# A change to a kernel

A Trainium2 kernel in Tile. Each change is traced through the code before it is run; then its result is given, and at the end why.

## The inputs

From the reference program:

~~~python
D_MODEL = 1024
BATCH = 1
SEQ = 256
DEPTH = 2
GRID_W = 64
NA_HEADS = 4
NA_HEAD_DIM = 64
NA_KH = 8
NA_KW = 16
NA_QB = 16
MLA_HEADS = 4
MLA_Q_LORA = 256
MLA_KV_LORA = 128
MLA_NOPE = 64
MLA_ROPE = 32
MLA_V = 64
GQA_HEADS = 8
GQA_KV_HEADS = 2
GQA_HEAD_DIM = 64
N_BRANCHES = 3
FFN_HIDDEN = -(-8 * D_MODEL // (3 * 256)) * 256
Q_BLOCK = 128
ROPE_THETA = 10000.0
AXIAL_THETA = 10000.0
NORM_EPS = 1e-6
N_MOD = 6
kernel_name = "hybrid_na_mla_gqa_encoder"
_drawn_inputs = setup_inputs
def setup_inputs(seed: int = 0) -> dict:
    key = jax.random.key(seed)
    ks = jax.random.split(key, 24)
    f32 = jnp.float32
    def w(k, shape, fan_in):
        return jax.random.normal(k, shape, f32) * fan_in ** -0.5
    def gain(k, shape):
        return 1.0 + 0.02 * jax.random.normal(k, shape, f32)
    L, D = DEPTH, D_MODEL
    return {
        "x": jax.random.normal(ks[0], (BATCH, SEQ, D), f32),
        "c": jax.random.normal(ks[1], (BATCH, D), f32),
        "ada_w": w(ks[2], (L, D, N_MOD * D), D),
        "ada_b": 0.02 * jax.random.normal(ks[3], (L, N_MOD * D), f32),
        "norm_mix_g": gain(ks[4], (L, D)),
        "norm_ffn_g": gain(ks[5], (L, D)),
        "w_in": w(ks[6], (L, D, _in_cols()), D),
        "na_rpb": 0.1 * jax.random.normal(ks[7], (L, NA_HEADS, 2 * NA_KH - 1, 2 * NA_KW - 1), f32),
        "mla_q_norm_g": gain(ks[8], (L, MLA_Q_LORA)),
        "mla_kv_norm_g": gain(ks[9], (L, MLA_KV_LORA)),
        "mla_w_uq": w(ks[10], (L, MLA_Q_LORA, MLA_HEADS * (MLA_NOPE + MLA_ROPE)), MLA_Q_LORA),
        "mla_w_ukv": w(ks[11], (L, MLA_KV_LORA, MLA_HEADS * (MLA_NOPE + MLA_V)), MLA_KV_LORA),
        "gqa_q_norm_g": gain(ks[12], (L, GQA_HEAD_DIM)),
        "gqa_k_norm_g": gain(ks[13], (L, GQA_HEAD_DIM)),
        "w_br_na": w(ks[14], (L, NA_HEADS * NA_HEAD_DIM, D), NA_HEADS * NA_HEAD_DIM),
        "w_br_mla": w(ks[15], (L, MLA_HEADS * MLA_V, D), MLA_HEADS * MLA_V),
        "w_br_gqa": w(ks[16], (L, GQA_HEADS * GQA_HEAD_DIM, D), GQA_HEADS * GQA_HEAD_DIM),
        "w_out": w(ks[17], (L, D, D), D),
        "ffn_w_gate_up": w(ks[18], (L, D, 2 * FFN_HIDDEN), D),
        "ffn_w_down": w(ks[19], (L, FFN_HIDDEN, D), FFN_HIDDEN),
        "final_norm_g": gain(ks[20], (D,)),
    }
def setup_inputs(seed=0):
    import zlib
    import numpy as np
    out = dict(_drawn_inputs(seed))
    spreads = {}
    factors = {'norm_mix_g': 6.47,
     'norm_ffn_g': 3.02,
     'na_rpb': 4.574,
     'mla_q_norm_g': 8.0,
     'mla_kv_norm_g': 8.0,
     'gqa_q_norm_g': 8.0,
     'gqa_k_norm_g': 8.0,
     'final_norm_g': 2.969}
    for name, (base, spread) in spreads.items():
        noise = np.random.default_rng([zlib.crc32(name.encode()), seed]).standard_normal(out[name].shape)
        drawn = base * np.exp(spread * noise) if base else spread * noise
        out[name] = __import__('jax').numpy.asarray(drawn.astype(out[name].dtype))
    for name, factor in factors.items():
        out[name] = (out[name] * factor).astype(out[name].dtype)
    return out
~~~

## The kernel

This version passes the check below. Parts that the changes do not touch are left out, as marked.

~~~python
from contextlib import ExitStack
import numpy as np
import concourse.bass as bass
import concourse.tile as tile
from concourse import mybir
from concourse._compat import with_exitstack
F32 = mybir.dt.float32
F32R = mybir.dt.float32r
AF = mybir.ActivationFunctionType
ALU = mybir.AluOpType
AX = mybir.AxisListType
P = 128
L = 2
S = 256
D = 1024
NT = S // P
KC = D // P
W = 64
EPS = 1e-6
NEG = -3.0e38
FF = 2816
FFC = FF // P
LAG = 4
DC = 9
DEF = 8
DH = 10
DM = 4
SD = 2
DO = 2
DG = 4
DN = 4
@with_exitstack
def encoder_kernel(ctx: ExitStack, tc: tile.TileContext, x, consts, cols, rows, ada_b, rpb, ada_w, w_in,
                   w_uq, w_ukv, w_na, w_mla, w_gqa, w_out, w_gu, w_dn, fng, out):
    nc = tc.nc
    cpool = ctx.enter_context(tc.tile_pool(name="cpool", bufs=1))
    act = ctx.enter_context(tc.tile_pool(name="act", bufs=2))
    rawp = ctx.enter_context(tc.tile_pool(name="rawp", bufs=5))
    spl = ctx.enter_context(tc.tile_pool(name="spl", bufs=7))
    s4p = ctx.enter_context(tc.tile_pool(name="s4p", bufs=12))
    s2p = ctx.enter_context(tc.tile_pool(name="s2p", bufs=2))
    tmp = ctx.enter_context(tc.tile_pool(name="tmp", bufs=6))
    ppl = ctx.enter_context(tc.tile_pool(name="ppl", bufs=5))
    modp = ctx.enter_context(tc.tile_pool(name="modp", bufs=2))
    smp = ctx.enter_context(tc.tile_pool(name="smp", bufs=4))
    psmm = ctx.enter_context(tc.tile_pool(name="psmm", bufs=4, space=bass.MemoryType.PSUM))
    pstp = ctx.enter_context(tc.tile_pool(name="pstp", bufs=3, space=bass.MemoryType.PSUM))
    pso = ctx.enter_context(tc.tile_pool(name="pso", bufs=1, space=bass.MemoryType.PSUM))
    uid = [0]
    def nm(s):
        uid[0] += 1
        return f"{s}_{uid[0]}"
    def t4(shape, dtype=F32):
        return s4p.tile(shape, dtype, tag="s4", name=nm("s4"))
    def t2(shape, dtype=F32):
        return tmp.tile(shape, dtype, tag="tm", name=nm("tm"))
    def sm(n):
        return smp.tile([P, n], F32, tag=f"sm{n}", name=nm("sm"))
    def tpb():
        return pstp.tile([P, 512], F32, tag="tp", name=nm("tp"))
    x_sb = cpool.tile([P, NT, D], F32, name="x_sb")
    NCOL = cols.shape[1]
    cols_sb = cpool.tile([P, NCOL], F32, name="cols_sb")
    nc.sync.dma_start(cols_sb, cols)
    NCON = consts.shape[1]
    con = cpool.tile([P, NCON], F32, name="con")
    nc.sync.dma_start(con, consts)
    o = 0
    axC = con[:, o:o + 128].rearrange("p (t d) -> p t d", t=NT); o += 128
    axS = con[:, o:o + 128].rearrange("p (t d) -> p t d", t=NT); o += 128
    mlC = con[:, o:o + 64].rearrange("p (t d) -> p t d", t=NT); o += 64
    mlS = con[:, o:o + 64].rearrange("p (t d) -> p t d", t=NT); o += 64
    mask = con[:, o:o + 64]; o += 64
    ident = con[:, o:o + P]; o += P
    ones = cpool.tile([P, 1], F32, name="ones")
    nc.vector.memset(ones, 1.0)
    onesr = cpool.tile([P, P], F32R, name="onesr")
    nc.vector.tensor_copy(onesr, ones.to_broadcast([P, P]))
    nhalf = cpool.tile([P, 8], F32, name="nhalf")
    nc.vector.memset(nhalf, -0.5)
    sc = cpool.tile([P, KC], F32, name="sc")
    nc.scalar.activation(sc, cols_sb[:, 0:KC], AF.Silu)
    def colp(l, kind, j0, n):
        base = KC + l * 64 + {"b": 0, "gm": 48, "gf": 56}[kind]
        return cols_sb[:, base + j0: base + j0 + n]
    def rstd_of(ms, n):
        r = sm(n)
        nc.gpsimd.tensor_tensor(out=r, in0=ms, in1=nhalf[:, 0:n], op=ALU.pow)
        return r
    mods = {}
    def col_mod(l, m, j0, n, acc):
        if (l, m) not in mods:
            mods[(l, m)] = modp.tile([P, KC], F32, tag=f"c{m}", name=nm("cm"))
        dst = mods[(l, m)][:, j0:j0 + n]
        ps = tpb()
        pv = ps.rearrange("p (j q) -> p j q", j=4)
        for j in range(n):
            nc.tensor.transpose(pv[:, j, :], acc[:, j * P:(j + 1) * P], ident)
        red = sm(4)[:, 0:n]
        nc.vector.tensor_reduce(out=red, in_=pv[:, 0:n, :], op=ALU.add, axis=AX.X)
        bcol = colp(l, "b", m * KC + j0, n)
        if m in (1, 4):
            r2 = sm(4)[:, 0:n]
            nc.vector.tensor_tensor(out=r2, in0=red, in1=bcol, op=ALU.add)
            g = colp(l, "gm" if m == 1 else "gf", j0, n)
            nc.vector.scalar_tensor_tensor(out=dst, in0=r2, scalar=1.0, in1=g, op0=ALU.add, op1=ALU.mult)
        else:
            nc.vector.tensor_tensor(out=dst, in0=red, in1=bcol, op=ALU.add)
    def ada_acc(acc, raw, kc0, nk):
        for j in range(nk):
            kc = kc0 + j
            if kc == 0:
                nc.vector.tensor_scalar_mul(acc, raw[:, j, :], sc[:, 0:1])
            else:
                nc.vector.scalar_tensor_tensor(out=acc, in0=raw[:, j, :], scalar=sc[:, kc:kc + 1], in1=acc,
                                               op0=ALU.mult, op1=ALU.add)
    def ada_quarter_load(l, m, q, u):
        c0 = m * D + q * 256
        raw = t4([P, 4, 256])
        nc.sync.dma_start(raw, ada_w[l, u * 512:(u + 1) * 512, c0:c0 + 256].rearrange("(k p) n -> p k n", p=P))
        return raw
    def ada_quarter_dve(l, ms, q, raws):
        accs = {m: modp.tile([P, 512], F32, tag="acc", name=nm("acc"))[:, 0:256] for m in ms}
        for kc in range(KC):
            for m in ms:
                ada_acc(accs[m], raws[(m, kc // 4)][:, kc % 4:kc % 4 + 1, :], kc, 1)
        for m in ms:
            col_mod(l, m, q * 2, 2, accs[m])
    def ada_quarter_pe(l, m, q, raws):
        if (l, m) not in mods:
            mods[(l, m)] = modp.tile([P, KC], F32, tag=f"c{m}", name=nm("cm"))
        ps = tpb()
        for kc in range(KC):
            nc.tensor.matmul(ps[0:1, 0:256], sc[:, kc:kc + 1], raws[(m, kc // 4)][:, kc % 4, :], start=(kc == 0),
# ... lines 135 to 142 left out
    def ada_units(l, m, hf, row):
        st = {}
        def unit(u):
            def go():
                if u == 0:
                    st["acc"] = modp.tile([P, 512], F32, tag="acc", name=nm("acc"))
                raw = rawp.tile([P, 2, 512], F32, tag="raw", name=nm("raw"))
                c0 = m * D + hf * 512
                nc.sync.dma_start(raw, ada_w[l, u * 256:(u + 1) * 256, c0:c0 + 512].rearrange("(k p) n -> p k n", p=P))
                ada_acc(st["acc"], raw, 2 * u, 2)
                if u == 3:
                    fin()
            return go
        def fin():
# ... lines 157 to 160 left out
            if hf == 0:
                mods[(l, m)] = modp.tile([P, D], F32, tag="G", name=nm("G"), bufs=1)
# ... lines 163 to 166 left out
            split_to(ah, al, acc)
            def b_():
                ps = tpb()
                nc.tensor.matmul(ps, onesr, ah, start=True, stop=False)
                nc.tensor.matmul(ps, onesr, al, start=False, stop=True)
                nc.vector.tensor_tensor(out=mods[(l, m)][:, hf * 512:(hf + 1) * 512], in0=ps, in1=bb, op=ALU.add)
            later(DG, b_)
        return [unit(u) for u in range(4)]
    def act_tiles():
        return (act.tile([P, KC, S], F32R, tag="hi", name=nm("hi")),
                act.tile([P, KC, S], F32R, tag="lo", name=nm("lo")))
    def split_to(hi_ap, lo_ap, src):
        nc.scalar.copy(hi_ap, src)
        nc.vector.tensor_tensor(out=lo_ap, in0=src, in1=hi_ap.bitcast(F32), op=ALU.subtract)
    def sumsq(t, hf, ss):
        junk = t2([P, 512])
        nc.scalar.activation(junk, x_sb[:, t, hf * 512:(hf + 1) * 512], AF.Square, scale=1.0 / 32.0,
                             accum_out=ss[:, hf:hf + 1])
    def x_rstd(t, ss):
        ms = sm(1)
        nc.gpsimd.tensor_scalar(out=ms, in0=ss[:, 0:1], scalar1=ss[:, 1:2], scalar2=EPS, op0=ALU.add, op1=ALU.add)
        return rstd_of(ms, 1)
    def x_scaled(t, r, hf):
        xs = t2([P, 512])
        nc.vector.tensor_scalar_mul(xs, x_sb[:, t, hf * 512:(hf + 1) * 512], r)
        return xs
    def transposed(xs):
        ps = tpb()
        pv = ps.rearrange("p (j q) -> p j q", j=4)
        for j in range(4):
            nc.tensor.transpose(pv[:, j, :], xs[:, j * P:(j + 1) * P], ident)
        return pv
    def modulate(t, kc0, n, xT, A, B, hT):
        full = t2([P, 512])
        fv = full.rearrange("p (j q) -> p j q", j=4)
        for j in range(n + 1):
            if j < n:
                kc = kc0 + j
                nc.scalar.activation(fv[:, j, :], xT[:, j, :], AF.Identity, scale=A[:, kc:kc + 1], bias=B[:, kc:kc + 1])
            if j >= 1:
                kc = kc0 + j - 1
                split_to(hT[0][:, kc, t * P:(t + 1) * P], hT[1][:, kc, t * P:(t + 1) * P], fv[:, j - 1, :])
    def norm(t, ss, A, B, hT):
        r = x_rstd(t, ss)
        xs = [x_scaled(t, r, hf) for hf in range(2)]
        def b_():
            for hf in range(2):
                modulate(t, hf * 4, 4, transposed(xs[hf]), A, B, hT)
        later(DN, b_)
    items = []
    state = {}
    def add(srcs, nk, n, mm, post=None, pre=()):
        items.append(dict(srcs=srcs, nk=nk, n=n, mm=mm, post=post, pre=list(pre)))
        return items[-1]
    def load_split(it):
        nk, n = it["nk"], it["n"]
        raw = rawp.tile([P, 2, 512], F32, tag="raw", name=nm("raw"))
        c = 0
        for src in it["srcs"]:
# ... lines 226 to 231 left out
        hi = spl.tile([P, 2, 512], F32R, tag="whi", name=nm("whi"))
        lo = spl.tile([P, 2, 512], F32R, tag="wlo", name=nm("wlo"))
        split_to(hi[:, 0:nk, 0:n], lo[:, 0:nk, 0:n], raw[:, 0:nk, 0:n])
        it["w"] = (hi, lo)
    def group(units_src, nkc, n, lhs, post, kc0=0, pres=None):
        ps = {}
        nu = (nkc + 1) // 2
        for u in range(nu):
            nk = min(2, nkc - 2 * u)
            def mm(t, it, u=u, nk=nk):
                if u == 0:
                    ps[t] = psmm.tile([P, 512], F32, tag="mm", name=nm("mm"))
                if it.get("native"):
                    for j in range(nk):
                        kc = 2 * u + j
                        nc.tensor.matmul(ps[t][:, 0:n], state["hF"][kc // 4][:, kc % 4, t * P:(t + 1) * P],
                                         it["w"][:, j, 0:n], start=(kc == 0), stop=(kc == nkc - 1))
                    return
                hi, lo = it["w"]
                for j in range(nk):
                    kc = 2 * u + j
                    first, last = kc == 0, kc == nkc - 1
                    nc.tensor.matmul(ps[t][:, 0:n], lhs(t, 0, kc), hi[:, j, 0:n], start=first, stop=False)
                    nc.tensor.matmul(ps[t][:, 0:n], lhs(t, 0, kc), lo[:, j, 0:n], start=False, stop=False)
                    nc.tensor.matmul(ps[t][:, 0:n], lhs(t, 1, kc), hi[:, j, 0:n], start=False, stop=last)
            pf = None
            if u == nu - 1:
                pf = lambda t: post(t, ps[t])
            add(units_src(u), nk, n, mm, pf)
    def lhs_of(T, off=0):
        return lambda t, part, kc: T[part][:, off + kc, t * P:(t + 1) * P]
    def kslice(w2d, c0, n):
        return lambda u: [w2d[u * 256:(u + 1) * 256, c0:c0 + n]]
    side = {}
    flush = set()
    cur = [0]
    deferred = []
    def later(k, fn):
        deferred.append((cur[0] + k, fn))
    def run_due(now):
        due = [f for d, f in deferred if d <= now]
        deferred[:] = [(d, f) for d, f in deferred if d > now]
        for f in due:
            f()
    def at(i, fn):
        side.setdefault(i, []).append(fn)
    ssn = {}
    def new_ss(key):
        ssn[key] = {t: smp.tile([P, 2], F32, tag="ss", name=nm("ss")) for t in range(NT)}
        return ssn[key]
    def layer(l):
        st = state.setdefault(l, {})
        if "hT" not in st:
            st["hT"] = None
        i0 = len(items)
        def params():
            rw = cpool.tile([P, 512], F32, tag="rw", name=nm("rw"))
            nc.sync.dma_start(rw, rows[l].partition_broadcast(P))
            st["rw"] = rw
            for nme, g0 in (("q", 384), ("k", 448)):
                gC = cpool.tile([P, NT, 64], F32, tag=f"gC{nme}", name=nm("gC"))
                gS = cpool.tile([P, NT, 64], F32, tag=f"gS{nme}", name=nm("gS"))
                g = rw[:, g0:g0 + 64]
                nc.gpsimd.tensor_tensor(out=gC, in0=axC, in1=g.unsqueeze(1).to_broadcast([P, NT, 64]), op=ALU.mult)
                gSv = gS.rearrange("p t (a b i) -> p t a b i", a=2, b=2)
                axv = axS.rearrange("p t (a b i) -> p t a b i", a=2, b=2)
                gv = g.rearrange("p (a b i) -> p a b i", a=2, b=2)
                for t in range(NT):
                    for b in range(2):
                        nc.gpsimd.tensor_tensor(out=gSv[:, t, :, b, :], in0=axv[:, t, :, b, :], in1=gv[:, :, 1 - b, :],
                                                op=ALU.mult)
                st["gC" + nme], st["gS" + nme] = gC, gS
            st["kpe"] = cpool.tile([P, NT, 32], F32, tag="kpe", name=nm("kpe"))
            st["rq"] = cpool.tile([P, NT, 8], F32, tag="rq", name=nm("rq"))
        def na_bias():
            st["bias"] = []
            for t in range(NT):
                hk = t4([P, 16, W])
                for r in range(2):
                    base = rpb[l, 2 * t + r]
                    src = bass.AP(tensor=base.tensor, offset=base.offset, ap=[[1, W], [127, 16], [1, W]])
                    nc.sync.dma_start(hk[r * W:(r + 1) * W], src)
                b = t4([P, 16, W])
                rev = bass.AP(tensor=hk.tensor, offset=hk.offset + W - 1, ap=[list(hk.ap[0]), [W, 16], [-1, W]])
                for h in range(4):
                    nc.gpsimd.tensor_tensor(out=b[:, 4 * h:4 * h + 4, :], in0=rev[:, 4 * h:4 * h + 4, :],
                                            in1=mask.unsqueeze(1).to_broadcast([P, 4, W]), op=ALU.add)
                st["bias"].append(b)
        def lazy(key, shape):
            if key not in st:
                st[key] = t4(shape)
            return st[key]
        win = w_in[l]
        def post_g1(t, ps):
            c = t2([P, 416])
            nc.scalar.copy(c, ps[:, 0:416])
            junk = t2([P, 512])
            s = sm(2)
            nc.scalar.activation(junk[:, 0:256], c[:, 0:256], AF.Square, scale=1.0 / 16.0, accum_out=s[:, 0:1])
            nc.scalar.activation(junk[:, 256:384], c[:, 256:384], AF.Square, scale=float(128.0 ** -0.5),
                                 accum_out=s[:, 1:2])
            ms = sm(2)
            nc.vector.tensor_scalar_add(ms, s, EPS)
            r = rstd_of(ms, 2)
            rw = st["rw"]
            cn = t2([P, 384])
            nc.vector.scalar_tensor_tensor(out=cn[:, 0:256], in0=c[:, 0:256], scalar=r[:, 0:1], in1=rw[:, 0:256],
                                           op0=ALU.mult, op1=ALU.mult)
            nc.vector.scalar_tensor_tensor(out=cn[:, 256:384], in0=c[:, 256:384], scalar=r[:, 1:2], in1=rw[:, 256:384],
                                           op0=ALU.mult, op1=ALU.mult)
            def b_():
                tpt = tpb()
                tv = tpt.rearrange("p (j q) -> p j q", j=4)
                for j in range(3):
                    nc.tensor.transpose(tv[:, j, :], cn[:, j * P:(j + 1) * P], ident)
                cT = t4([P, 2, 3, P], F32R)
                st.setdefault("cT", {})[t] = cT
                split_to(cT[:, 0], cT[:, 1], tv[:, 0:3, :])
                kr = c[:, 384:416]
                kpe = st["kpe"][:, t, :]
                a = sm(32)
                nc.gpsimd.tensor_tensor(out=a, in0=kr, in1=mlC[:, t, :], op=ALU.mult)
                b = sm(32)
                for h in range(2):
                    nc.gpsimd.tensor_tensor(out=b[:, h * 16:(h + 1) * 16], in0=kr[:, (1 - h) * 16:(2 - h) * 16],
                                            in1=mlS[:, t, h * 16:(h + 1) * 16], op=ALU.mult)
                nc.gpsimd.tensor_tensor(out=kpe, in0=a, in1=b, op=ALU.add)
            later(DC, b_)
        def post_ga(t, ps):
            q = t2([P, 512])
            nc.scalar.copy(q, ps)
            def b_():
                tpt = tpb()
                tv = tpt.rearrange("p (j q) -> p j q", j=4)
                for j in range(4):
                    nc.tensor.transpose(tv[:, j, :], q[:, j * P:(j + 1) * P], ident)
                nc.scalar.copy(lazy("qkT", [P, 4, S])[:, :, t * P:(t + 1) * P], tv)
            later(DEF, b_)
        def rope64(dst, tmpv, xin, C, Sg, H):
            xv = xin.rearrange("p (h d) -> p h d", h=H)
            nc.vector.tensor_tensor(out=dst.rearrange("p (h d) -> p h d", h=H), in0=xv,
                                    in1=C.unsqueeze(1).to_broadcast([P, H, 64]), op=ALU.mult)
            x5 = xin.rearrange("p (h a b i) -> p h a b i", h=H, a=2, b=2)
            t5 = tmpv.rearrange("p (h a b i) -> p h a b i", h=H, a=2, b=2)
            s4 = Sg.rearrange("p (a b i) -> p a b i", a=2, b=2)
            for b in range(2):
                nc.vector.tensor_tensor(out=t5[:, :, :, b, :], in0=x5[:, :, :, 1 - b, :],
                                        in1=s4[:, :, b, :].unsqueeze(1).to_broadcast([P, H, 2, 16]), op=ALU.mult)
            nc.vector.tensor_tensor(out=dst, in0=dst, in1=tmpv, op=ALU.add)
        def post_gc(t, ps):
            g = lazy("gcv", [P, NT, 512])[:, t, :]
            nc.scalar.copy(g, ps)
            k = g[:, 256:384]
            junk = t2([P, 512])
            nc.scalar.activation(junk[:, 0:128], k, AF.Square, scale=0.125)
            ssk = sm(2)
            nc.vector.tensor_reduce(out=ssk, in_=junk[:, 0:128].rearrange("p (h d) -> p h d", h=2), op=ALU.add, axis=AX.X)
            ms = sm(2)
            nc.vector.tensor_scalar_add(ms, ssk, EPS)
            r = rstd_of(ms, 2)
            rt = t2([P, 512])
            rope64(rt[:, 0:128], rt[:, 128:256], k, st["gCk"][:, t, :], st["gSk"][:, t, :], 2)
            kd = rt[:, 256:512].rearrange("p (h u d) -> p h u d", h=2, u=2)
            for u in range(2):
                nc.vector.tensor_tensor(out=kd[:, :, u, :], in0=rt[:, 0:128].rearrange("p (h d) -> p h d", h=2),
                                        in1=r.unsqueeze(2).to_broadcast([P, 2, 64]), op=ALU.mult)
            def b_():
                tpt = tpb()
                tv = tpt.rearrange("p (j q) -> p j q", j=4)
                for j in range(2):
                    nc.tensor.transpose(tv[:, j, :], rt[:, 256 + j * P:256 + (j + 1) * P], ident)
                if t == 0:
                    st["kcT"] = s2p.tile([P, 2, S], F32, tag="s2", name=nm("kcT"))
                nc.scalar.copy(st["kcT"][:, :, t * P:(t + 1) * P], tv[:, 0:2, :])
            later(DEF, b_)
        def post_gd(t, ps):
            q = t2([P, 512])
# ... lines 409 to 418 left out
            rope64(rt, a, q, st["gCq"][:, t, :], st["gSq"][:, t, :], 8)
            def b_():
                tpt = tpb()
                tv = tpt.rearrange("p (j q) -> p j q", j=4)
                for j in range(4):
                    nc.tensor.transpose(tv[:, j, :], rt[:, j * P:(j + 1) * P], ident)
                nc.scalar.copy(lazy("qcT", [P, 4, S])[:, :, t * P:(t + 1) * P], tv)
            later(DEF, b_)
        def heads_T(src, dst, t):
            tpt = tpb()
            tv = tpt.rearrange("p (j q) -> p j q", j=4)
            for h in range(4):
                nc.tensor.transpose(tv[0:96, h, :], src[:, h * 96:(h + 1) * 96], ident)
            nc.scalar.copy(dst[0:96, :, t * P:(t + 1) * P], tv[0:96, :, :])
        def post_uq(t, ps):
# ... lines 434 to 437 left out
            a = t2([P, 2, 4, 32])
            nc.vector.tensor_tensor(out=a[:, 0], in0=pe, in1=mlC[:, t, :].unsqueeze(1).to_broadcast([P, 4, 32]),
                                    op=ALU.mult)
            for b in range(2):
                nc.vector.tensor_tensor(out=a[:, 1, :, b * 16:(b + 1) * 16], in0=pe[:, :, (1 - b) * 16:(2 - b) * 16],
                                        in1=mlS[:, t, b * 16:(b + 1) * 16].unsqueeze(1).to_broadcast([P, 4, 16]),
                                        op=ALU.mult)
            nc.vector.tensor_tensor(out=pe, in0=a[:, 0], in1=a[:, 1], op=ALU.add)
            later(DEF, lambda: heads_T(q, lazy("qmT", [P, 4, S]), t))
        def post_ukv(t, ps):
            pv = ps.rearrange("p (h u d) -> p h u d", h=4, u=2)
            if t == 0:
                st["vb"] = s2p.tile([P, NT, 256], F32, tag="s2", name=nm("vb"))
            k = t2([P, 384])
            kv = k.rearrange("p (h d) -> p h d", h=4)
            nc.scalar.copy(st["vb"][:, t, :].rearrange("p (h d) -> p h d", h=4), pv[:, :, 1, :])
            nc.scalar.copy(kv[:, :, 0:64], pv[:, :, 0, :])
            nc.vector.tensor_copy(kv[:, :, 64:96], st["kpe"][:, t, :].unsqueeze(1).to_broadcast([P, 4, 32]))
            later(DEF, lambda: heads_T(k, lazy("kmT", [P, 4, S]), t))
        hlhs = lambda t, part, kc: st["hT"][part][:, kc, t * P:(t + 1) * P]
        clhs = lambda off: (lambda t, part, kc: st["cT"][t][:, part, off + kc, :])
        group(kslice(win, 768, 416), 8, 416, hlhs, post_g1)
        group(kslice(win, 0, 512), 8, 512, hlhs, post_ga)
        iGC = len(items)
        group(lambda u: [win[u * 256:(u + 1) * 256, 512:768], win[u * 256:(u + 1) * 256, 1696:1952]], 8, 512, hlhs,
              post_gc)
        if l == 0:
            a, b = items[i0:i0 + 4], items[i0 + 4:i0 + 8]
            items[i0:i0 + 8] = [v for ab in zip(a, b) for v in ab]
            for v in items[i0:i0 + 8]:
                v["native"] = True
        group(lambda u: [w_uq[l]], 2, 384, clhs(0), post_uq)
        group(lambda u: [w_ukv[l]], 1, 512, clhs(2), post_ukv)
        iGD = len(items)
        group(kslice(win, 1184, 512), 8, 512, hlhs, post_gd)
        iG = len(items)
        st["gate"] = {}
        def post_gate(gi):
            def f(t, ps):
                if t == 0:
                    st["gate"][gi] = t4([P, NT, 512])
                nc.scalar.activation(st["gate"][gi][:, t, :], ps, AF.Tanh, scale=0.5)
            return f
        for gi in range(6):
            group(kslice(win, 1952 + gi * 512, 512), 8, 512, hlhs, post_gate(gi))
        iB = len(items)
        def scores(branch, hs):
            ops = []
            for h in hs:
                if branch == "mla":
                    q = lambda t, h=h: st["qmT"][0:96, h, t * P:(t + 1) * P]
                    k = st["kmT"][0:96, h, :]
                else:
                    rows_ = slice((h % 2) * 64, (h % 2) * 64 + 64)
                    src, kk = ("qkT", st["qkT"][rows_, 2 + h // 2, :]) if branch == "na" else \
                        ("qcT", st["kcT"][rows_, h // 4, :])
                    q = lambda t, h=h, rows_=rows_, src=src: st[src][rows_, h // 2, t * P:(t + 1) * P]
                    k = kk
                sv = tpb().rearrange("p (t k) -> p t k", t=NT)
                ops.append((q, k, sv))
            for t in range(NT):
                for q, k, sv in ops:
                    nc.tensor.matmul(sv[:, t, :], q(t), k, start=True, stop=True)
            return [sv for _, _, sv in ops]
        def softmax(branch, h, sv, d):
            hs = h % 4
            pt = ppl.tile([P, NT, S], F32, tag="pp", name=nm("P"))
            src = sv
            if branch == "na":
                for t in range(NT):
                    nc.vector.scalar_tensor_tensor(
                        out=pt[:, t, :], in0=sv[:, t, :], scalar=0.125,
                        in1=st["bias"][t].rearrange("p (h r) c -> p h (r c)", h=4)[:, h, :],
                        op0=ALU.mult, op1=ALU.add)
                src = pt
            mx = sm(2)
            nc.vector.tensor_reduce(out=mx, in_=src, op=ALU.max, axis=AX.X, negate=True)
            scale = [1.0, 1.0]
            nb = mx
            if branch == "mla":
                scale = [float(96.0 ** -0.5)] * 2
                nb = sm(2)
                nc.vector.tensor_scalar_mul(nb, mx, scale[0])
            elif branch == "gqa":
                scale = [st["rq"][:, t, h:h + 1] for t in range(NT)]
                nb = sm(2)
                nc.vector.tensor_tensor(out=nb, in0=mx, in1=st["rq"][:, :, h], op=ALU.mult)
            if hs == 0:
                st["rs"] = smp.tile([P, NT, 4], F32, tag="rs", name=nm("rs"))
            d["rs"] = st["rs"]
            for t in range(NT):
                nc.scalar.activation(pt[:, t, :], src[:, t, :], AF.Exp, bias=nb[:, t:t + 1], scale=scale[t],
                                     accum_out=d["rs"][:, t, hs:hs + 1])
            d["pt"] = pt
        def attn_heads(branch, heads):
            ds = {h: {} for h in heads}
            def s1():
                for h, sv in zip(heads, scores(branch, heads)):
                    softmax(branch, h, sv, ds[h])
            def s2(h):
                d = ds[h]
                tp_ = tpb()
                tv = tp_.rearrange("p (k q) -> p k q", k=NT)
                for k in range(NT):
                    for t in range(NT):
                        nc.tensor.transpose(tv[:, k, t * P:(t + 1) * P], d["pt"][:, t, k * P:(k + 1) * P], ident)
                ptT = ppl.tile([P, NT, S], F32, tag="pp", name=nm("PT"))
                if h % 2 == 0:
                    nc.vector.tensor_copy(ptT, tv)
                else:
                    nc.scalar.copy(ptT, tv)
                d["ptT"] = ptT
            def s3(h):
                d = ds[h]
                hs = h % 4
                ptT = d["ptT"]
                if hs == 0:
                    st["o"] = pso.tile([P, 512], F32, tag="o", name=nm("o"))
                ov = st["o"].rearrange("p (t h d) -> p t h d", t=NT, h=4)
                for t in range(NT):
                    for k in range(NT):
                        if branch == "na":
                            v = st["gcv"][:, k, h * 64:(h + 1) * 64]
                        elif branch == "mla":
                            v = st["vb"][:, k, h * 64:(h + 1) * 64]
                        else:
                            v = st["gcv"][:, k, 384 + (h // 4) * 64:384 + (h // 4 + 1) * 64]
                        nc.tensor.matmul(ov[:, t, hs, :], ptT[:, k, t * P:(t + 1) * P], v, start=(k == 0),
                                         stop=(k == NT - 1))
                if hs == 3:
                    rc = smp.tile([P, NT, 4], F32, tag="rc", name=nm("rc"))
                    nc.vector.reciprocal(rc, d["rs"])
                    on = t2([P, 512])
                    nv = on.rearrange("p (t h d) -> p t h d", t=NT, h=4)
                    nc.vector.tensor_tensor(out=nv, in0=ov, in1=rc.unsqueeze(3).to_broadcast([P, NT, 4, 64]), op=ALU.mult)
                    if st.get("oT") is None:
                        st["oT"] = act_tiles()
                    def b_():
                        tp2 = tpb()
                        t2v = tp2.rearrange("p (j q) -> p j q", j=2)
                        for j in range(2):
                            for t in range(NT):
                                nc.tensor.transpose(t2v[:, j, t * P:(t + 1) * P],
                                                    on[:, t * 256 + j * P:t * 256 + (j + 1) * P], ident)
                        c0 = {"na": 0, "mla": 2, "gqa": 4 + 2 * (h // 4)}[branch]
                        split_to(st["oT"][0][:, c0:c0 + 2, :], st["oT"][1][:, c0:c0 + 2, :], t2v)
                    later(DO, b_)
            return [(s1 if i == 0 else None, lambda h=h: s2(h), lambda h=h: s3(h)) for i, h in enumerate(heads)]
        tasks = []
        for h in range(0, 4, 2):
            tasks += attn_heads("na", (h, h + 1))
        for h in range(4):
            tasks += attn_heads("mla", (h,))
        for h in range(0, 8, 2):
            tasks += attn_heads("gqa", (h, h + 1))
        s = iG
        span = (iB - 2) - s
        seq = []
        for i in range(len(tasks) + 2):
            for stage in range(3):
                if 0 <= i - stage < len(tasks):
                    seq.append(tasks[i - stage][stage])
        for i, f in enumerate(seq):
            if f is not None:
                at(s + (i * span) // len(seq), f)
        flush.add(i0)
        at(i0, params)
        at(i0 + 8, na_bias)
        st["m"] = {}
        def post_br(bi, cg):
            def f(t, ps):
                g = st["gate"][bi * 2 + cg][:, t, :]
                if bi == 0:
                    m = t2([P, 512])
                    st["m"][t] = m
                    nc.vector.scalar_tensor_tensor(out=m, in0=g, scalar=1.0, in1=ps, op0=ALU.add, op1=ALU.mult)
                    return
                m = st["m"][t]
                y = t2([P, 512])
                nc.vector.scalar_tensor_tensor(out=y, in0=g, scalar=1.0, in1=ps, op0=ALU.add, op1=ALU.mult)
                nc.gpsimd.tensor_tensor(out=m, in0=m, in1=y, op=ALU.add)
                if bi == 2:
                    if st.get("mT") is None:
                        st["mT"] = act_tiles()
                    def b_():
                        tpt = tpb()
                        tv = tpt.rearrange("p (j q) -> p j q", j=4)
                        for j in range(4):
                            nc.tensor.transpose(tv[:, j, :], m[:, j * P:(j + 1) * P], ident)
                        hi = st["mT"][0][:, cg * 4:cg * 4 + 4, t * P:(t + 1) * P]
                        lo = st["mT"][1][:, cg * 4:cg * 4 + 4, t * P:(t + 1) * P]
                        nc.scalar.mul(hi, tv, 0.5)
                        nc.vector.scalar_tensor_tensor(out=lo, in0=tv, scalar=0.5, in1=hi.bitcast(F32), op0=ALU.mult,
                                                       op1=ALU.subtract)
                    later(DM, b_)
            return f
        olhs = lambda off: (lambda t, part, kc: st["oT"][part][:, off + kc, t * P:(t + 1) * P])
        for cg in range(2):
            for bi, (wt, nk, off) in enumerate(((w_na[l], 2, 0), (w_mla[l], 2, 2), (w_gqa[l], 4, 4))):
                group(kslice(wt, cg * 512, 512), nk, 512, olhs(off), post_br(bi, cg))
        iO = len(items)
        flush.add(iO)
        def post_res(key, m, after, half=None):
            def f_(cg):
                def f(t, ps):
                    G = mods[(l, m)][:, cg * 512:(cg + 1) * 512]
                    xa = x_sb[:, t, cg * 512:(cg + 1) * 512]
                    y = t2([P, 512])
                    nc.vector.tensor_tensor(out=y, in0=ps, in1=G, op=ALU.mult)
                    nc.vector.tensor_tensor(out=xa, in0=xa, in1=y, op=ALU.add)
                    if key not in ssn:
                        new_ss(key)
                    sumsq(t, cg, ssn[key][t])
                    if cg == 1:
                        after(t)
# ... lines 653 to 656 left out
        def after_mix(t):
            if t == 0:
                st["h2T"] = act_tiles()
            norm(t, ssn[(l, "f")][t], mods[(l, 4)], mods[(l, 3)], st["h2T"])
# ... lines 661 to 669 left out
        def hid_out(gi, n, t, sgv, up):
            hd = t2([P, 512])
            nc.vector.tensor_tensor(out=hd[:, 0:n], in0=sgv, in1=up, op=ALU.mult)
            nj = n // P
            def b_():
                tpt = tpb()
                tv = tpt.rearrange("p (j q) -> p j q", j=4)
                for j in range(nj):
                    nc.tensor.transpose(tv[:, j, :], hd[:, j * P:(j + 1) * P], ident)
                ht = t4([P, 2, 4, P], F32R)
                st["hid"][(gi, t)] = ht
                split_to(ht[:, 0, 0:nj], ht[:, 1, 0:nj], tv[:, 0:nj])
            later(DH, b_)
        def post_gt(gi):
            def f(t, ps):
                sg = t2([P, 512])
                nc.scalar.activation(sg, ps, AF.Silu)
                st["sg"][(gi, t)] = sg
            return f
        def post_up(gi):
            return lambda t, ps: hid_out(gi, 512, t, st["sg"][(gi, t)], ps)
        def post_last(t, ps):
            sg = t2([P, 512])
            nc.scalar.activation(sg[:, 0:256], ps[:, 0:256], AF.Silu)
            hid_out(5, 256, t, sg[:, 0:256], ps[:, 256:512])
# ... lines 695 to 717 left out
        def half_ffn(t):
            if l + 1 == L:
                xg = ppl.tile([P, 512], F32, tag="pp", name=nm("xg"))
                nc.gpsimd.tensor_tensor(out=xg, in0=x_sb[:, t, 0:512], in1=state["fng"][:, 0:512], op=ALU.mult)
                state.setdefault("xg", {})[t] = xg
# ... lines 723 to 727 left out
        def spread(units, a, b):
            n = len(units)
            for i, f in enumerate(units):
                at(a + (i * (b - a)) // n, f)
# ... lines 732 to 737 left out
            def load_fng():
                f = t4([P, D])
                nc.sync.dma_start(f, fng.partition_broadcast(P))
                state["fng"] = f
# ... lines 742 to 749 left out
    def first_a():
# ... lines 751 to 756 left out
        for t in range(NT):
# ... lines 758 to 760 left out
            for hf in range(2):
                xT0[(t, hf)] = ppl.tile([P, 4, P], F32, tag="pp", name=nm("xT"))
                nc.scalar.copy(xT0[(t, hf)], transposed(x_scaled(t, r, hf)))
        state[0]["hT"] = act_tiles()
    def first_q(q):
# ... lines 766 to 772 left out
        if q % 2 == 0:
            state.setdefault("hF", []).append(spl.tile([P, 4, S], F32, tag="wlo" if q else "whi", name=nm("hF")))
# ... lines 775 to 782 left out
    def run_mm(t, i):
        it = items[i]
        it["mm"](t, it)
        if it["post"]:
            it["post"](t)
    def step(t, i):
        run_due(cur[0])
        run_mm(t, i)
        cur[0] += 1
# ... lines 792 to 817 left out
    def cs(pos):
        half = 16
        inv = f(1.0) / (f(10000.0) ** (np.arange(half, dtype=f) / f(half)))
        ang = (pos[:, None] * inv[None, :]).astype(f)
        c, s = np.cos(ang).astype(f), np.sin(ang).astype(f)
        return np.concatenate([c, c], 1), np.concatenate([-s, s], 1)
# ... lines 824 to 827 left out
    def tok(a):
        return a.reshape(NT, P, -1).transpose(1, 0, 2).reshape(P, -1)
# ... lines 830 to 838 left out
    def col(v):
        return v.reshape(-1, P).T
    cols = np.concatenate([col(a["c"].reshape(D))] + [
        np.concatenate([col(a["ada_b"][l]), col(a["norm_mix_g"][l]), col(a["norm_ffn_g"][l])], 1) for l in range(L)], 1)
    rows = np.concatenate([a["mla_q_norm_g"], a["mla_kv_norm_g"], a["gqa_q_norm_g"], a["gqa_k_norm_g"]], 1)
# ... lines 844 to 853 left out
def kernel(**inputs):
# ... lines 855 to 858 left out
    for name, arr in _layout(inputs):
        arr = np.ascontiguousarray(arr)
        arrays[f"in_{name}_dram"] = arr
        args.append(nc.dram_tensor(f"in_{name}_dram", arr.shape, mybir.dt.from_np(arr.dtype), kind="ExternalInput").ap())
    args.append(nc.dram_tensor("out_0_dram", (S, D), F32, kind="ExternalOutput").ap())
# ... lines 864 to 868 left out
~~~

## The check

Each version is built for the chip and then run in the instruction-level simulator with its race detector on. The run must end, and the outputs must be finite and agree with the reference within bounds. A version can fail by a data race, a semaphore race, a deadlock, NaN or inf, wrong values, a read of memory that it has not written, or a refusal by the build. The simulator fills memory that was never written with NaN and refuses most reads of bytes that still belong to an earlier tile. Tile gives a tile its slot at its first write; tiles of one tag take their slots in the order in which the code first writes them, while other ready work may be reordered; a deadlock over slots is found when the kernel is built. The race detector takes semaphore waits and drains, with what follows from them, as order. Queue order serves between TensorE's matmuls and transposes, except in the row-tile case below; on another engine it does not order a compute instruction's write after an earlier compute instruction's read, whatever the distance. It also counts as data races, when nothing orders them, two engines on one PSUM bank and 32-partition quadrant, reads included; two matmuls from different row tiles of one tiling mode into one bank and quadrant; and two Pool instructions in which different Q7 cores both read or both write the same 16 partitions, the cores being counted from each operand's start partition. A wait on an engine's compute instruction covers its earlier compute instructions. Most reads of SBUF or PSUM bytes last written under another tensor's name are refused, padding included.

## Change 1, to the kernel above

~~~diff
--- before.py
+++ after.py
@@ -26,7 +26,6 @@
 DH = 10
 DM = 4
 SD = 2
-DO = 2
 DG = 4
 DN = 4
 @with_exitstack
@@ -40,7 +39,7 @@
     s4p = ctx.enter_context(tc.tile_pool(name="s4p", bufs=12))
     s2p = ctx.enter_context(tc.tile_pool(name="s2p", bufs=2))
     tmp = ctx.enter_context(tc.tile_pool(name="tmp", bufs=6))
-    ppl = ctx.enter_context(tc.tile_pool(name="ppl", bufs=5))
+    ppl = ctx.enter_context(tc.tile_pool(name="ppl", bufs=6))
     modp = ctx.enter_context(tc.tile_pool(name="modp", bufs=2))
     smp = ctx.enter_context(tc.tile_pool(name="smp", bufs=4))
     psmm = ctx.enter_context(tc.tile_pool(name="psmm", bufs=4, space=bass.MemoryType.PSUM))
@@ -285,13 +284,15 @@
             st["hT"] = None
         i0 = len(items)
         def params():
-            rw = cpool.tile([P, 512], F32, tag="rw", name=nm("rw"))
-            nc.sync.dma_start(rw, rows[l].partition_broadcast(P))
+            rw = cpool.tile([P, 384], F32, tag="rw", name=nm("rw"))
+            nc.sync.dma_start(rw, rows[l, 0:384].partition_broadcast(P))
             st["rw"] = rw
-            for nme, g0 in (("q", 384), ("k", 448)):
+            gg = t2([P, 128])
+            nc.sync.dma_start(gg, rows[l, 384:512].partition_broadcast(P))
+            for nme, g0 in (("q", 0), ("k", 64)):
                 gC = cpool.tile([P, NT, 64], F32, tag=f"gC{nme}", name=nm("gC"))
                 gS = cpool.tile([P, NT, 64], F32, tag=f"gS{nme}", name=nm("gS"))
-                g = rw[:, g0:g0 + 64]
+                g = gg[:, g0:g0 + 64]
                 nc.gpsimd.tensor_tensor(out=gC, in0=axC, in1=g.unsqueeze(1).to_broadcast([P, NT, 64]), op=ALU.mult)
                 gSv = gS.rearrange("p t (a b i) -> p t a b i", a=2, b=2)
                 axv = axS.rearrange("p t (a b i) -> p t a b i", a=2, b=2)
@@ -489,18 +490,15 @@
                     k = st["kmT"][0:96, h, :]
                 else:
                     rows_ = slice((h % 2) * 64, (h % 2) * 64 + 64)
-                    src, kk = ("qkT", st["qkT"][rows_, 2 + h // 2, :]) if branch == "na" else \
+                    src, k = ("qkT", st["qkT"][rows_, 2 + h // 2, :]) if branch == "na" else \
                         ("qcT", st["kcT"][rows_, h // 4, :])
                     q = lambda t, h=h, rows_=rows_, src=src: st[src][rows_, h // 2, t * P:(t + 1) * P]
-                    k = kk
-                sv = tpb().rearrange("p (t k) -> p t k", t=NT)
-                ops.append((q, k, sv))
+                ops.append((q, k, tpb().rearrange("p (t k) -> p t k", t=NT)))
             for t in range(NT):
                 for q, k, sv in ops:
                     nc.tensor.matmul(sv[:, t, :], q(t), k, start=True, stop=True)
             return [sv for _, _, sv in ops]
-        def softmax(branch, h, sv, d):
-            hs = h % 4
+        def softmax(branch, h, sv):
             pt = ppl.tile([P, NT, S], F32, tag="pp", name=nm("P"))
             src = sv
             if branch == "na":
@@ -522,84 +520,68 @@
                 scale = [st["rq"][:, t, h:h + 1] for t in range(NT)]
                 nb = sm(2)
                 nc.vector.tensor_tensor(out=nb, in0=mx, in1=st["rq"][:, :, h], op=ALU.mult)
-            if hs == 0:
-                st["rs"] = smp.tile([P, NT, 4], F32, tag="rs", name=nm("rs"))
-            d["rs"] = st["rs"]
+            rs = sm(2)
             for t in range(NT):
                 nc.scalar.activation(pt[:, t, :], src[:, t, :], AF.Exp, bias=nb[:, t:t + 1], scale=scale[t],
-                                     accum_out=d["rs"][:, t, hs:hs + 1])
-            d["pt"] = pt
-        def attn_heads(branch, heads):
-            ds = {h: {} for h in heads}
+                                     accum_out=rs[:, t:t + 1])
+            rc = sm(2)
+            nc.vector.reciprocal(rc, rs)
+            for t in range(NT):
+                nc.scalar.activation(pt[:, t, :], pt[:, t, :], AF.Copy, scale=rc[:, t:t + 1])
+            return pt
+        def attn_pair(branch, h0):
+            pts, ptTs = [], [None, None]
             def s1():
-                for h, sv in zip(heads, scores(branch, heads)):
-                    softmax(branch, h, sv, ds[h])
-            def s2(h):
-                d = ds[h]
-                tp_ = tpb()
-                tv = tp_.rearrange("p (k q) -> p k q", k=NT)
+                svs = scores(branch, (h0, h0 + 1))
+                for i in range(2):
+                    pts.append(softmax(branch, h0 + i, svs[i]))
+            def s2(i):
+                tv = tpb().rearrange("p (k q) -> p k q", k=NT)
                 for k in range(NT):
                     for t in range(NT):
-                        nc.tensor.transpose(tv[:, k, t * P:(t + 1) * P], d["pt"][:, t, k * P:(k + 1) * P], ident)
-                ptT = ppl.tile([P, NT, S], F32, tag="pp", name=nm("PT"))
-                if h % 2 == 0:
-                    nc.vector.tensor_copy(ptT, tv)
+                        nc.tensor.transpose(tv[:, k, t * P:(t + 1) * P], pts[i][:, t, k * P:(k + 1) * P], ident)
+                ptTs[i] = ppl.tile([P, NT, S], F32, tag="pp", name=nm("PT"))
+                if i == 0:
+                    nc.vector.tensor_copy(ptTs[i], tv)
                 else:
-                    nc.scalar.copy(ptT, tv)
-                d["ptT"] = ptT
-            def s3(h):
-                d = ds[h]
-                hs = h % 4
-                ptT = d["ptT"]
-                if hs == 0:
-                    st["o"] = pso.tile([P, 512], F32, tag="o", name=nm("o"))
-                ov = st["o"].rearrange("p (t h d) -> p t h d", t=NT, h=4)
-                for t in range(NT):
-                    for k in range(NT):
+                    nc.scalar.copy(ptTs[i], tv)
+            def s3():
+                j = (h0 % 4) // 2
+                if j == 0:
+                    st["o"] = pso.tile([P, 2, S], F32, tag="o", name=nm("o"))
+                ov = st["o"]
+                for k in range(NT):
+                    for i in range(2):
+                        h = h0 + i
                         if branch == "na":
                             v = st["gcv"][:, k, h * 64:(h + 1) * 64]
                         elif branch == "mla":
                             v = st["vb"][:, k, h * 64:(h + 1) * 64]
                         else:
                             v = st["gcv"][:, k, 384 + (h // 4) * 64:384 + (h // 4 + 1) * 64]
-                        nc.tensor.matmul(ov[:, t, hs, :], ptT[:, k, t * P:(t + 1) * P], v, start=(k == 0),
+                        nc.tensor.matmul(ov[i * 64:(i + 1) * 64, j, :], v, ptTs[i][:, k, :], start=(k == 0),
                                          stop=(k == NT - 1))
-                if hs == 3:
-                    rc = smp.tile([P, NT, 4], F32, tag="rc", name=nm("rc"))
-                    nc.vector.reciprocal(rc, d["rs"])
-                    on = t2([P, 512])
-                    nv = on.rearrange("p (t h d) -> p t h d", t=NT, h=4)
-                    nc.vector.tensor_tensor(out=nv, in0=ov, in1=rc.unsqueeze(3).to_broadcast([P, NT, 4, 64]), op=ALU.mult)
+                if j == 1:
                     if st.get("oT") is None:
                         st["oT"] = act_tiles()
-                    def b_():
-                        tp2 = tpb()
-                        t2v = tp2.rearrange("p (j q) -> p j q", j=2)
-                        for j in range(2):
-                            for t in range(NT):
-                                nc.tensor.transpose(t2v[:, j, t * P:(t + 1) * P],
-                                                    on[:, t * 256 + j * P:t * 256 + (j + 1) * P], ident)
-                        c0 = {"na": 0, "mla": 2, "gqa": 4 + 2 * (h // 4)}[branch]
-                        split_to(st["oT"][0][:, c0:c0 + 2, :], st["oT"][1][:, c0:c0 + 2, :], t2v)
-                    later(DO, b_)
-            return [(s1 if i == 0 else None, lambda h=h: s2(h), lambda h=h: s3(h)) for i, h in enumerate(heads)]
-        tasks = []
-        for h in range(0, 4, 2):
-            tasks += attn_heads("na", (h, h + 1))
-        for h in range(4):
-            tasks += attn_heads("mla", (h,))
-        for h in range(0, 8, 2):
-            tasks += attn_heads("gqa", (h, h + 1))
+                    c0 = {"na": 0, "mla": 2, "gqa": 4 + 2 * (h0 // 4)}[branch]
+                    split_to(st["oT"][0][:, c0:c0 + 2, :], st["oT"][1][:, c0:c0 + 2, :], ov)
+            return [s1, s3, lambda: s2(0), lambda: s2(1)]
+        pairs = []
+        for br in ("na", "mla", "gqa"):
+            pairs += [attn_pair(br, h) for h in range(0, 8 if br == "gqa" else 4, 2)]
         s = iG
         span = (iB - 2) - s
         seq = []
-        for i in range(len(tasks) + 2):
-            for stage in range(3):
-                if 0 <= i - stage < len(tasks):
-                    seq.append(tasks[i - stage][stage])
+        for p in range(len(pairs) + 2):
+            if p < len(pairs):
+                seq.append(pairs[p][0])
+            if p >= 2:
+                seq.append(pairs[p - 2][1])
+            if 1 <= p <= len(pairs):
+                seq += pairs[p - 1][2:]
         for i, f in enumerate(seq):
-            if f is not None:
-                at(s + (i * span) // len(seq), f)
+            at(s + (i * span) // len(seq), f)
         flush.add(i0)
         at(i0, params)
         at(i0 + 8, na_bias)
~~~

### Trace

**1. The diff, hunk by hunk.**
- `DO` goes away, with its only printed user `later(DO, b_)`.
- `ppl` goes from 5 to 6 buffers. Tag `pp` is 2048 B per partition.
- `params`: `rw` shrinks from 512 to 384 columns. The two GQA gain rows move to `gg = t2([P, 128])`, tag `tm`, with offsets 0 and 64.
- `scores`: renaming only.
- `softmax`: `rs` and a new `rc` are `sm(2)` tiles. Two `AF.Copy` activations scale `pt` in place. Tag `rs` disappears.
- `attn_heads` becomes `attn_pair`. MLA now takes heads in pairs. PV writes O transposed into `pso`, on 64-partition halves. The tile `on`, tag `rc` and the output transposes go. `split_to` reads `ov` directly.
- The schedule has 8 pairs of 4 entries, so 32 entries over the same span.

**2. Gain rows.** `rows` holds 256 + 128 + 64 + 64 = 512 columns. `rw` needs 0:256 and 256:384, which `post_g1` reads. The q gain was at 384 and is now `gg[:, 0:64]`; the k gain was at 448 and is now `gg[:, 64:128]`. The DMA writes all 128 columns before the Pool reads. No deferred function keeps `gg`. Closed by `g = gg[:, g0:g0 + 64]`.

**3. PV shape and layout.** `v` is [128 keys, 64] and `ptTs[i][:, k, :]` is [128 keys, 256 queries], so the output is [64, 256]. That fits `ov[i * 64:(i + 1) * 64, j, :]`. For h0=0, i=1, j=0, head 1 lands on partitions 64 to 127 of chunk 0. For h0=2, i=0, head 2 lands on partitions 0 to 63 of chunk 1. The old chunk row was h·64+d = 128j + 64i + d, the same place. GQA h0=2 gives c0=4 and h0=6 gives c0=6, as before.

**4. Do the interleaved groups clear each other?** The order is k0/i0 start, k0/i1 start, k1/i0, k1/i1. The PSUM page of the Trainium skill bounds a first matmul's clearing to the bank and the quadrants it writes. i=0 writes quadrants 0 and 1, i=1 writes quadrants 2 and 3. They are disjoint. At j=1 the start clears bits over the columns of j=0, but that sum is complete and data are kept. The tile is 2·256·4 = 2048 B, one bank. Both matmuls contract over 128 rows, so no different row tiles meet.

**5. Reads of `ov`.** `scalar.copy` writes `hi`; the Vector subtract needs `hi`, so the two engines take the bank in turn. The next j=0 start writes after both, with `pso` at one buffer. All four written rectangles (i=0,1 and j=0,1) cover [128, 2, 256]. No NaN remains.

**6. Normalisation.** Each `rs[:, t:t + 1]` is written by an Exp, then `reciprocal` reads both. The in-place Copy works element by element with a [P, 1] scale, and the ScalarE page allows a pointer scale. Dividing P before PV equals dividing O afterwards. `sm2` has 4 slots: MLA takes mx, nb, rs, rc. The next head's mx reuses the first mx, whose last reader was nb. Its nb follows the first head's Exp reads. No cycle.

**7. Slots of `pp`.** p=0 writes P0 (2 tiles). p=1 writes P1 and PT0 (6 in use). p=2 writes P2 into P0's slots, already transposed; s3(0) frees PT0; PT1 takes those. A middle trip p=5 holds P5, P4, PT3 before s3(3) and then PT4. p=9 runs only s3(7). Six slots suffice.

**8. Is MLA's first s1 now too early?** Old: entry 9 of 48, 9·22//48 = 4, item iG+4. New: entry 4 of 32, 4·22//32 = 2, item iG+2. `kmT` for t=1 comes from `ukv` at item iG-5. If t=1 trails by LAG=4, it runs in iteration iG-1, and DEF=8 steps later falls in iteration iG+3. Side work run at its own item would then come before this write. `SD = 2` has no printed use; a side delay of two would put s1 in iteration iG+4, after the write, and the span ending at iB-2 fits such a delay. The loop is left out, so this stays open and carries no verdict. GQA's s1 goes from 9 to 12·22//32 = 8, after iteration iG+7. The last entry is 31·22//32 = 21, before the `oT` readers at iB.

**9. SBUF space, in bytes per partition, new version.**
- `cpool`: x_sb 8192, cols (8+128)·4 = 544, con 576·4 = 2304, ones 32, onesr 512, nhalf 32, sc 32, rw 1536, four gC/gS 2048, kpe 256, rq 64. Sum 15552.
- `act`: 2 tags · 2 · 8192 = 32768. Running 48320.
- `rawp`: 5·4096 = 20480. Running 68800.
- `spl`: 2 tags · 7 · 4096 = 57344. Running 126144.
- `s4p`: 12·4096 = 49152. Running 175296.
- `s2p`: 4096. Running 179392.
- `tmp`: 6·2048 = 12288. Running 191680.
- `ppl`: 6·2048 = 12288. Running 203968.
- `modp`: acc 4096, G 4096, c0/c1/c3/c4 256. Running 212416.
- `smp`: sm1, sm2, sm4, ss at 128 each, sm32 512. Sum 1024. Running 213440.

**10. Against the limit.** The SBUF page gives 224 KiB less 16 KiB of DMA scratch: 229376 - 16384 = 212992. The new total is 448 over. The old one was 213440 - 2048 + 512 + 256 = 212160, 832 under, which agrees with its passing. Growth is 2048 for `pp`, less 512 for `rw` and 256 for tags `rs` and `rc`: net 1280, more than 832.

**11. Could padding explain the excess?** Without rounding up to 32 B, sm1, sm2, sm4, ss and ones save 112+96+64+96+28 = 396. The total is then 213044, still 52 over. Omitted lines can only add tiles here, such as an `sm8` in `post_gd`. The scratch size may be set in `kernel`, partly left out; a smaller one would move the limit.

**12. Weighing.** The arithmetic, layout, PSUM bits and slot rotation close. The MLA start time depends on the omitted loop. The space total passes 208 KiB on every schedule and would be met first, at the build. The forecast is a refusal for lack of SBUF, with a reserve perhaps set in hidden lines as the main doubt.

Verdict before the run: the build refuses it (chance of passing: 40 in 100).

### Result

The version was refused by the build.

~~~text
ValueError: Not enough space for pool "smp" with 1.125 kb per partition, max_allocated=0 in MemoryType.SB. There was 0.40625 kb per partition left
  Pool allocated at kernel.py:44
  line 847, in kernel: encoder_kernel(tc, *args)
~~~

## Trying a fix

Step 10 found this overrun. The message gives `smp` 1.125 kb, 1152 B, with 0.40625 kb, 416 B, left, so 736 B are missing. The sixth `ppl` buffer costs 2048 B; five suffice once each PV stage precedes the next scores in `seq`.

~~~diff
--- before.py
+++ after.py
@@ -40,5 +40,5 @@
     s2p = ctx.enter_context(tc.tile_pool(name="s2p", bufs=2))
     tmp = ctx.enter_context(tc.tile_pool(name="tmp", bufs=6))
-    ppl = ctx.enter_context(tc.tile_pool(name="ppl", bufs=6))
+    ppl = ctx.enter_context(tc.tile_pool(name="ppl", bufs=5))
     modp = ctx.enter_context(tc.tile_pool(name="modp", bufs=2))
     smp = ctx.enter_context(tc.tile_pool(name="smp", bufs=4))
@@ -575,8 +575,8 @@
         seq = []
         for p in range(len(pairs) + 2):
+            if p >= 2:
+                seq.append(pairs[p - 2][1])
             if p < len(pairs):
                 seq.append(pairs[p][0])
-            if p >= 2:
-                seq.append(pairs[p - 2][1])
             if 1 <= p <= len(pairs):
                 seq += pairs[p - 1][2:]
~~~

Five buffers leave 2464 B for the 1152 B of `smp`. Each trip frees two PT tiles before `s1` takes two slots. Four P tiles and the first PT then make five, and the second PT takes the slot just transposed. MLA's first scores move from item iG+2 to iG+3, and GQA's stay at iG+8. The main doubt is still the left-out side loop, which must run MLA's scores after `kmT` is complete. Chance of passing: 80 in 100.

The patched version read memory that it had not written, or went out of bounds.

~~~text
RuntimeError: Attempt to read data for sbuf tensor s4_181_733 (id: 163) accessed memory that's potentially conflicting with
  - s4_79_357 (line 53, id: 76)
~~~

### A second try, on top of the first

The build now passes, so the space fault is gone and one it hid shows. `s4_181_733` is read where its bytes still hold `s4_79_357`. The tile is likely `kmT`, read in both its `t` halves by MLA's first `scores`. For t=1 `ukv` is item iG-5; LAG=4 puts it in iteration iG-1, and DEF=8 steps write that half of `kmT` in iteration iG+3. The 32-entry `seq` puts those scores at entry 5, and 5*22//32 = 3, item iG+3. Side work likely runs before the steps of its own item, with no delay. The passing kernel had 9*22//48 = 4. The repair can supply iG+4. Starting at `s = iG + 1` makes span 21: 1 + 5*21//32 = 4, GQA's first scores return to iG+9, and the last entry stays at iG+21.

~~~diff
--- before.py
+++ after.py
@@ -571,5 +571,5 @@
         for br in ("na", "mla", "gqa"):
             pairs += [attn_pair(br, h) for h in range(0, 8 if br == "gqa" else 4, 2)]
-        s = iG
+        s = iG + 1
         span = (iB - 2) - s
         seq = []
~~~

MLA's first scores follow the second half of `kmT`, and GQA's at iG+9 follow `qcT`, written in iteration iG+7. The last PV stage stays at iG+21, before the readers of `oT`. The last scores that free NA, MLA and GQA tiles run no later than in the passing kernel, so tag `s4` gets no tighter. Five slots still suffice for `pp`. The remaining doubt is the left-out loop, or a fault in the new PV layout. Chance of passing: 85 in 100.

The patched version passed the check.

The run confirms the later start at `s = iG + 1`; that `kmT` was the tile read too early still rests on guesses at the left-out loop, and the patched version was not run on a chip. The patch cures both faults for the check. It gives up the sixth `ppl` buffer and lets the head pairs overlap less. The swap in `seq` was never tested alone, so the need for it is not proven.

## Why change 1 failed

The deciding rule is pool capacity: all SBUF pools open at the same time must fit together, in line with the message and the SBUF page's usable size. The change grew the pools by 1280 bytes net: 2048 for `pp`, less 512 for `rw` and 256 for tags `rs` and `rc`. The kernel before it had 1280 - 736 = 544 bytes free, which protected these lines.

The second fault follows the rule that in most reads every byte must have been last written under the tile's own name. Side work placed by `at` follows an item number, while the second half of `kmT` likely comes from work deferred by a count of steps. The rebuilt `seq` has MLA's first scores at entry 4 of 32, and at entry 5 after the first try, where the old one had them at entry 9 of 48. Over the same span that is an earlier item, likely ahead of that write.

On a chip. The build refuses this version, so no program exists and nothing reaches a chip.

The trace in hindsight. The forecast was right, and for the real cause. Steps 9 to 11 decided it; the net growth of 1280 in step 10 is exact.

Step 9 is false in "Sum 1024": the message gives `smp` 1152. Its "Running 212416" would leave 576 bytes under the 212992 taken from the SBUF page's figures, while the message leaves 416. Step 10 is therefore false in "448 over" and "832 under": the values are 736 and 544. The missing 128 in `smp` is likely an `sm8` tag in the left-out part of `post_gd`, as step 11 guessed; the printed lines do not account for the other 160.

The doubt about a reserve set in `kernel` is settled: no smaller one rescued this version. Step 8 asked the right question. With the space fault gone, a start at item iG+3 failed and one at iG+4 passed. That fits its reading that side work runs at its own item, before the write in iteration iG+3, and speaks against the side delay of two that it weighed. The left-out loop was not shown, so the mechanism remains an inference.

To carry over. When a change adds a pool buffer to a kernel near the SBUF limit, net the bytes of every grown, shrunk and removed tag, padding included, and compare that with the free space; unprinted tiles can only shrink it. When it also rebuilds a list of tasks spread over a fixed span, recompute each task's item against the deferred write that it reads.
